# A change to a kernel

A Trainium2 kernel in raw Bass. Each change is traced through the code before it is run; then its result is given, and at the end why.

## The inputs

From the reference program:

~~~python
D_MODEL = 1024
BATCH = 1
SEQ = 512
DEPTH = 1
DEC_BATCH = 8
DEC_SEQ = 8
PAST_LEN = 4096
PAGE_SIZE = 128
RET_HEADS = 4
RET_DK = 128
RET_DV = 128
GLA_HEADS = 4
GLA_DK = 64
GLA_DV = 128
GLA_GATE_RANK = 16
GLA_GATE_NORM = 16.0
CHUNK = 64
ROPE_BASE = 10000.0
N_EXPERTS = 64
TOP_K = 8
N_GROUPS = 8
TOPK_GROUPS = 4
EXPERT_FF = 256
SHARED_FF = 256
ROUTED_SCALE = 2.5
MOE_BLOCK = 128
EPS = 1e-6
RET_QK_W = RET_HEADS * RET_DK
RET_V_W = RET_HEADS * RET_DV
GLA_QK_W = GLA_HEADS * GLA_DK
GLA_V_W = GLA_HEADS * GLA_DV
MIX_W = RET_V_W + GLA_V_W
IN_WIDTHS = (RET_QK_W, RET_QK_W, RET_V_W, RET_V_W,
             GLA_QK_W, GLA_QK_W, GLA_V_W, GLA_V_W, GLA_GATE_RANK)
IN_W = sum(IN_WIDTHS)
IN_SPLITS = tuple(int(s) for s in np.cumsum(IN_WIDTHS)[:-1])
kernel_name = "hybrid_retention_gla_moe_step"
_drawn_inputs = setup_inputs
def setup_inputs(seed: int = 0) -> dict:
    key = jax.random.key(seed)
    ks = jax.random.split(key, 32)
    f32 = jnp.float32
    def nrm(k, shape, scale):
        return jax.random.normal(k, shape, f32) * scale
    L = DEPTH
    D = D_MODEL
    return {
        "x_prompt": nrm(ks[0], (BATCH, SEQ, D), 1.0),
        "x_sample": nrm(ks[1], (DEC_BATCH, DEC_SEQ, D), 1.0),
        "state_ret": nrm(ks[2], (L, DEC_BATCH, RET_HEADS, RET_DK, RET_DV), 0.5),
        "state_gla": nrm(ks[3], (L, DEC_BATCH, GLA_HEADS, GLA_DK, GLA_DV), 1.0),
        "c_prompt": nrm(ks[4], (BATCH, D), 1.0),
        "c_sample": nrm(ks[5], (DEC_BATCH, D), 1.0),
        "w_ada": nrm(ks[6], (L, D, 6 * D), 0.2 * D ** -0.5),
        "b_ada": nrm(ks[7], (L, 6 * D), 0.02),
        "norm_pre_mix": 1.0 + nrm(ks[8], (L, D), 0.05),
        "norm_post_mix": 1.0 + nrm(ks[9], (L, D), 0.05),
        "norm_pre_ffn": 1.0 + nrm(ks[10], (L, D), 0.05),
        "norm_post_ffn": 1.0 + nrm(ks[11], (L, D), 0.05),
        "w_in": nrm(ks[12], (L, D, IN_W), D ** -0.5),
        "gla_gate_up": nrm(ks[13], (L, GLA_GATE_RANK, GLA_QK_W), GLA_GATE_RANK ** -0.5),
        "gla_gate_bias": nrm(ks[14], (L, GLA_QK_W), 0.1),
        "ret_norm_w": 1.0 + nrm(ks[15], (L, RET_HEADS, RET_DV), 0.05),
        "ret_norm_b": nrm(ks[16], (L, RET_HEADS, RET_DV), 0.02),
        "gla_norm_w": 1.0 + nrm(ks[17], (L, GLA_HEADS, GLA_DV), 0.05),
        "w_out": nrm(ks[18], (L, MIX_W, D), MIX_W ** -0.5),
        "w_router": nrm(ks[19], (L, D, N_EXPERTS), D ** -0.5),
        "router_bias": nrm(ks[20], (L, N_EXPERTS), 0.01),
        "w_exp_gate": nrm(ks[21], (L, N_EXPERTS, D, EXPERT_FF), D ** -0.5),
        "w_exp_up": nrm(ks[22], (L, N_EXPERTS, D, EXPERT_FF), D ** -0.5),
        "w_exp_down": nrm(ks[23], (L, N_EXPERTS, EXPERT_FF, D), EXPERT_FF ** -0.5),
        "w_sh_gate": nrm(ks[24], (L, D, SHARED_FF), D ** -0.5),
        "w_sh_up": nrm(ks[25], (L, D, SHARED_FF), D ** -0.5),
        "w_sh_down": nrm(ks[26], (L, SHARED_FF, D), SHARED_FF ** -0.5),
    }
def setup_inputs(seed=0):
    import zlib
    import numpy as np
    out = dict(_drawn_inputs(seed))
    spreads = {}
    factors = {'norm_post_mix': 6.328,
     'norm_pre_ffn': 2.808,
     'norm_post_ffn': 8.0,
     'ret_norm_w': 6.888,
     'ret_norm_b': 8.0,
     'gla_norm_w': 5.802}
    for name, (base, spread) in spreads.items():
        noise = np.random.default_rng([zlib.crc32(name.encode()), seed]).standard_normal(out[name].shape)
        drawn = base * np.exp(spread * noise) if base else spread * noise
        out[name] = jnp.asarray(drawn.astype(out[name].dtype))
    for name, factor in factors.items():
        out[name] = (out[name] * factor).astype(out[name].dtype)
    return out
~~~

## The kernel

This version passes the check below. Parts that the changes do not touch are left out, as marked.

~~~python
import concourse.bass as bass
from concourse import mybir
from concourse.alu_op_type import AluOpType as ALU
from contextlib import ExitStack
import numpy as np
F32 = mybir.dt.float32
F32R = mybir.dt.float32r
BF16 = mybir.dt.bfloat16
I32 = mybir.dt.int32
U32 = mybir.dt.uint32
ACT = mybir.ActivationFunctionType
AX = mybir.AxisListType
P = 128
D = 1024
KT = D // P
SEQ, SB, SS = 512, 8, 8
NS = SB * SS
N = SEQ + NS
PT = SEQ // P
NT = PT + 1
ROWS = [P] * PT + [NS]
H, DK, GK, DV, RANK = 4, 128, 64, 128, 16
HP = H // 2
CH = 64
NCH = SEQ // CH
RET_W, GK_W = H * DK, H * GK
# ... lines 27 to 31 left out
C_GA = C_GG + RET_W
IN_W = C_GA + RANK
# ... lines 34 to 39 left out
NCOND = 1 + SB
CG = 32
# ... lines 42 to 51 left out
AHEAD = 5
GATHER_AHEAD = 4
SPLIT = 7
PARTS = ((0, 4), (4, SPLIT))
XQ = 128
INFO = 6
# ... lines 58 to 71 left out
CONST_W = _width
FIRST_W = _consts["ones"][0]
MOD0 = CONST_W
PROJ0 = MOD0 + 6 * D
WORK0 = PROJ0 + NT * IN_W
HT0 = WORK0 + 10752
# ... lines 78 to 112 left out
    half = DK // 2
# ... lines 114 to 129 left out
    put("selp", np.tile(np.eye(CG)[:, [0] * P], (4, 1)))
# ... lines 131 to 138 left out
def hybrid_step(nc, x_prompt, x_sample, state_ret, state_gla, c_prompt, c_sample, w_ada, b_ada, norm_pre_mix,
# ... lines 140 to 143 left out
    with ctx:
# ... lines 145 to 148 left out
        def over_arena(name, at, shape, dt=F32R):
            with nc.sbuf_tensor(name + "_from", [P, at], F32), nc.sbuf_tensor(name, shape, dt) as t:
                return t
        GW = 300
        NG = IN_W // GW
# ... lines 154 to 160 left out
        down_lo = over_arena("down_lo", MOD0 + FK * D, [P, FK, D])
        actT_hi = over_arena("actT_hi", MOD0 + 2 * FK * D, [P, 2, FK, T])
        actT_lo = over_arena("actT_lo", MOD0 + 2 * FK * D + 2 * FK * T, [P, 2, FK, T])
        gu_hi = [over_arena(f"gu_hi{n}", at, [P, 2, SPLIT, FF]) for n, at in enumerate((WORK0 + W_COLS[0] + W_COLS[1], HT0))]
        gu_lo = [over_arena(f"gu_lo{n}", at, [P, 2, KT, FF]) for n, at in enumerate(GU_AT)]
        w_gu = [over_arena(f"w_gu{n}", at, [P, 2, KT, FF], F32) for n, at in enumerate(GU_AT)]
        POS0 = PROJ0 + 10 * D
# ... lines 168 to 175 left out
        def region(at, *dims, rows=P, start=0):
            n = int(np.prod(dims))
            v = arena[start:start + rows, at:at + n]
            if len(dims) == 2:
                return v.rearrange("p (a b) -> p a b", a=dims[0])
            if len(dims) == 3:
                return v.rearrange("p (a b c) -> p a b c", a=dims[0], b=dims[1])
            if len(dims) == 4:
                return v.rearrange("p (a b c d) -> p a b c d", a=dims[0], b=dims[1], c=dims[2])
            return v
        def K(name, rows=P):
            o, n = _consts[name]
            return arena[0:rows, o:o + n]
        ident = K("ident")
        proj = region(PROJ0, NT, IN_W)
        hT = region(HT0, KT, N)
        cond = region(_consts["dret"][0] + D, D, rows=NCOND)
        NC1 = KT // 2
        w_mod1 = [region(PROJ0 + n * KT * 512, KT, 512) for n in range(3)]
        xT = region(PROJ0 + 3 * KT * 512, KT, N)
        mod1 = [region(PROJ0 + 3 * KT * 512 + KT * N + n * 512, 512) for n in range(2)]
        assert 3 * KT * 512 + KT * N + 2 * 512 <= NT * IN_W
# ... lines 198 to 209 stand in the diff
        x_pair = region(HT0, 2, D)
        assert WORK0 + 3 * KT * GW == WORK0 + 7200 and 4800 + D <= 6 * D and KT * (SEQ + 2 * NS) == 5 * D
        x_buf = region(WORK0 + 8192, 2, D)
        w_in_buf = region(WORK0, KT, GW)
# ... lines 214 to 218 left out
        sq_junk2 = region(PROJ0 + 6 * D, D)
        bc2_tmp = region(PROJ0 + 5 * D, D)
# ... lines 221 to 228 left out
        rot = region(WORK0 + 8192, 4, 2 * H * 64)
        qkT = region(HT0, 2 * H, N)
        pr = region(WORK0 + 2048, 2, 1280)
        PR_OFF = [0, 512, 896, 1152]
        pr_s = region(WORK0 + 4608, NS, rows=NS)
        qm_r = region(WORK0 + 4672, SB, NS)
        qg_r = region(WORK0 + 5184, NS)
        v_by_seq = region(WORK0 + 5248, SB, DV, rows=NS)
        ret_out = region(WORK0 + 6272, H, DV)
        gated = [region(at, 2, GK_W) for at in (WORK0, WORK0 + 512, WORK0 + 1024, WORK0 + 1536, WORK0 + 10240)]
        glT = region(WORK0 + 2560, 3, HP, P)
        p_gla = region(WORK0 + 3328, H, P)
        s_gla = region(WORK0 + 3840, NCH + 1, HP, DV)
        z_buf = region(WORK0 + 6784, NT, GK_W)
        ex = region(WORK0 + 6784, 4, GK_W)
        softplus = region(WORK0 + 8064, NT, GK_W)
# ... lines 245 to 264 left out
        def small(*dims, rows=P):
            at = small_at[0]
# ... lines 267 to 306 left out
        ps = ctx.enter_context(nc.psum_tensor("ps", [P, 8, 512], F32))
        xT_ps = ps[:, 4:6, :].rearrange("p b (q n) -> p (b q) n", n=XQ)[:, :, 0:T]
        s_const = sem("consts_in")
        s_cond = sem("cond_in")
        s_rows = sem("rows_first_sample_rows_and_gla_state_in")
        s_small = sem("small_in")
        s_wada = [sem(f"w_ada_in{n}") for n in range(4)]
        s_ada = sem("w_ada_used")
# ... lines 315 to 319 left out
        s_fold = sem("mod_folded")
# ... lines 321 to 329 left out
        s_wlo = sem("w_in_low_ready")
# ... lines 331 to 336 left out
        s_pj_ev = sem("proj_prompt_ready")
        s_pjh = sem("proj_sample_half_ready")
        s_pjs = sem("proj_sample_ready")
# ... lines 340 to 448 left out
        D_BANK, END_BANK = 7, 1
# ... lines 450 to 461 left out
        @block.sync
        def _(sp):
# ... lines 464 to 469 stand in the diff
                sp.dma_start(w_in_buf, win[:, :, bass.ds(g * GW, GW)]).then_inc(s_win, 16)
            for t in range(2):
                sp.dma_start(x_tile[t], tok_rows(x_prompt, x_sample, t)).then_inc(s_x[t], 16)
            sp.dma_start(x_pair, x_prompt[0, 2 * P:4 * P, :].rearrange("(t p) d -> p t d", p=P)).then_inc(s_fx, 16)
            sp.dma_start(x_tile[PT][0:NS], tok_rows(x_prompt, x_sample, PT)).then_inc(s_rows, 16)
            sp.dma_start(first_rows.rearrange("p a k -> p (a k)"), norm_pre_mix[:, :]).then_inc(s_rows, 16)
            load_mod1(0)
            win = w_in[0].rearrange("(k p) n -> p k n", p=P)
            load_win(0)
# ... lines 479 to 482 left out
            sp.wait_ge(s_wlo, 1)
            load_win(1)
            sp.wait_ge(s_ss, NT)
            sp.wait_ge(s_hT, NT + KT)
            sp.wait_ge(s_hTl, NT + 2 * NC1)
            sp.dma_start(arena[:, FIRST_W:CONST_W], consts[:, FIRST_W:CONST_W]).then_inc(s_const, 16)
            sp.dma_start(gate_up[:, :], gla_gate_up[0]).then_inc(s_small, 16)
# ... lines 490 to 513 stand in the diff
            mod_row = mod_rows.rearrange("(g c r) n -> g r c n", g=2, c=4)
            mod_all = mod_rows.rearrange("(c r) n -> r c n", c=8)
            def load_w_out(k, n, s):
                sp.dma_start(w_out_buf[:, k:k + n], w_out[0, k * P:(k + n) * P].rearrange("(k p) n -> p k n", p=P)).then_inc(s, 16)
# ... lines 518 to 548 stand in the diff
            sp.wait_ge(s_mst, 16)
            sp.dma_start(bc2[:, 0:2].rearrange("p a (c n) -> p (a c) n", n=512), mod_row[0, 0:1].broadcast_to([P, 4, 512])).then_inc(s_bc2, 16)
            for i in range(14, 16):
                load_mod2(i)
# ... lines 553 to 559 left out
            store_mod2(1)
# ... lines 561 to 563 left out
            sp.dma_start(bc2[:, 2].rearrange("p (c n) -> p c n", n=512), mod_row[1, 0:1, 0:2].broadcast_to([P, 2, 512])).then_inc(s_bc2, 16)
# ... lines 565 to 573 left out
            for n, w in enumerate((w_sh_gate, w_sh_up)):
                sp.dma_start(w_sh[:, :, n * FF:(n + 1) * FF],
                             w[0].rearrange("(p k) f -> p k f", k=KT)).then_inc(s_rows, 16)
            sp.dma_start(w_sh_down_buf, w_sh_down[0].rearrange("(p k) d -> p k d", k=FK)).then_inc(s_rows, 16)
            sp.wait_ge(s_mt, 6)
            for b in range(SB):
                sp.dma_start(bc2_sample[b * SS:(b + 1) * SS].rearrange("p a (c n) -> p (a c) n", n=512),
                             mod_all[1 + b:2 + b, 0:6].broadcast_to([SS, 6, 512])).then_inc(s_bcg, 16)
# ... lines 582 to 628 left out
            sp.dma_start(bcg2[0].rearrange("p (c n) -> p c n", n=512), mod_row[1, 0:1, 2:4].broadcast_to([P, 2, 512])).then_inc(s_bcg, 16)
            for b in range(SB):
                sp.dma_start(bcg2[1][b * SS:(b + 1) * SS].rearrange("p (c n) -> p c n", n=512),
                             mod_row[1, 1 + b:2 + b, 2:4].broadcast_to([SS, 2, 512])).then_inc(s_bcg, 16)
            last = last_turn(sp)
# ... lines 634 to 638 left out
            def rank_rows(to, first, k, t):
                sp.dma_start(to[0:ROWS[t], 0:k], by_rank[t * P:t * P + ROWS[t], first:first + k]).then_inc(s_yb[t], 16)
            load_down(last * U + RING, RING, True)
            sp.wait_ge(s_free, last * U + 2)
            for t in range(2):
                sp.wait_ge(s_gu, last * U + (t + 1))
                rank_rows(ranks_low[t], 0, 4, t)
            load_down(last * U + 3, 3, True)
            for t in range(2, NT):
                if t == 2:
                    sp.wait_ge(s_gu, last * U + 3)
# ... lines 650 to 652 left out
            sp.wait_ge(s_gu, last * U + 4)
            for rows, buf in kept(N, shared):
                sp.dma_start(buf, rows).then_inc(s_bcg, 16)
            sp.wait_ge(s_free, last * U + 4)
            sp.wait_ge(s_dlo, last * U + 3)
# ... lines 658 to 660 left out
            sp.wait_ge(s_y, last * U + U)
# ... lines 662 to 673 left out
        def _(g):
            steps = [0]
            def step(ins):
                steps[0] += 1
                ins.then_inc(s_g, 1)
                g.wait_ge(s_g, steps[0])
# ... lines 680 to 734 left out
            last = last_turn(g)
# ... lines 736 to 739 left out
            g.wait_ge(s_ys[U - 1], 16 * last + 16)
# ... lines 741 to 746 left out
        def _(a):
            steps = [0]
            def step(ins):
                steps[0] += 1
                ins.then_inc(s_a, 1)
                a.wait_ge(s_a, steps[0])
# ... lines 753 to 757 left out
            a.sem_inc(s_pj_ev, PT)
# ... lines 759 to 761 left out
            def square(t):
# ... lines 763 to 767 left out
                else:
                    a.wait_ge(s_rows, 32)
# ... lines 770 to 772 left out
            def xT_first_half(t):
                R = ROWS[t]
                a.wait_ge(s_tr, 2 * t + 1)
                a.activation(xT[:, 0:4, t * P:t * P + R], ps[:, 2 * (t % 2)].rearrange("p (k r) -> p k r", k=4)[:, :, 0:R],
                             ACT.Copy).then_inc(s_hT, 1)
# ... lines 778 to 782 left out
            def hT_high_part(c):
                a.wait_ge(s_fold, c + 1)
                if c == 0:
                    a.wait_ge(s_hT, NT)
                    a.wait_ge(s_hTl, NT)
                for k in (2 * c, 2 * c + 1):
                    a.activation(hT_hi[:, k, 0:SEQ], xT[:, k, 0:SEQ], ACT.Identity, scale=scale1[:, k, 0:1], bias=shift1[:, k, 0:1]).then_inc(s_hT, 1)
            square(0)
            square(1)
            square(2)
            xT_first_half(0)
            square(3)
            xT_first_half(1)
            square(4)
            for t in range(2, NT):
                xT_first_half(t)
            for c in range(NC1):
                mod1_rows(c)
                hT_high_part(c)
                if c == 0:
                    high_part(0, 0)
            def projected(g):
                for t in range(PT):
                    a.wait_ge(s_pj, g * NT + (t + 1))
                    a.activation(proj[0:ROWS[t], t, bass.ds(g * GW, GW)], ps[0:ROWS[t], t, 0:GW],
                                 ACT.Copy).then_inc(s_pj_ev, 1)
            high_part(1, 1)
            projected(0)
            with a.Fori(1, NG // 2) as i:
# ... lines 812 to 814 left out
            projected(NG - 1)
# ... lines 816 to 973 left out
            def gate_up_high(j, b, part, turns):
# ... lines 975 to 977 left out
                ks = slice(*PARTS[part])
                a.activation(gu_hi[b % RING][:, :, ks], w_gu[b % U][:, :, ks], ACT.Copy).then_inc(s_ghi, 1)
# ... lines 980 to 1024 left out
            last = last_turn(a)
            with a.Fori(0, last) as i:
                turn(i, False)
            turn(last, True)
# ... lines 1029 to 1034 left out
        def _(v):
            steps = [0]
            def step(ins):
                steps[0] += 1
                ins.then_inc(s_v, 1)
                v.wait_ge(s_v, steps[0])
            def mark(ins, s, k):
                ins.then_inc(s, 1)
                v.wait_ge(s, k)
# ... lines 1044 to 1052 left out
            def mod1_fold(c):
                ks = slice(2 * c, 2 * c + 2)
                cols = ps[:, 7, P + c * 4 * NCOND:P + (c + 1) * 4 * NCOND].rearrange("p (a k c) -> p a k c", a=2, k=2)
                def wide(n):
                    return first_rows[:, n, ks].unsqueeze(2).broadcast_to([P, 2, NCOND])
                v.wait_ge(s_mod_T, c + 1)
                step(v.tensor_tensor(scale1[:, ks], cols[:, 1], wide(1), ALU.add))
                step(v.tensor_tensor(shift1[:, ks], cols[:, 0], wide(0), ALU.add))
                mark(v.scalar_tensor_tensor(out=scale1[:, ks], in0=scale1[:, ks], scalar=1.0, in1=wide(2), op0=ALU.add, op1=ALU.mult), s_fold, c + 1)
            def hT_low_part(c):
                ks = slice(2 * c, 2 * c + 2)
                if c == 0:
                    v.wait_ge(s_hT, NT)
                    v.wait_ge(s_hTl, NT)
                for k in (2 * c, 2 * c + 1):
                    o = v.tensor_scalar(hT_full[:, k], xT[:, k, 0:SEQ], scale1[:, k, 0:1], shift1[:, k, 0:1], ALU.mult, ALU.add)
                step(o)
                v.wait_ge(s_hT, NT + 2 * c + 2)
                v.tensor_tensor(hT_lo[:, ks], hT_full[:, ks], hT_hi[:, ks, 0:SEQ].bitcast(F32), ALU.subtract).then_inc(s_hTl, 1)
                h = xT[:, ks, SEQ:N]
                h4 = h.rearrange("p k (b s) -> p k b s", b=SB)
                by_token = [a[:, ks, 1:NCOND].unsqueeze(3).broadcast_to([P, 2, SB, SS]) for a in (scale1, shift1)]
                step(v.tensor_tensor(h4, h4, by_token[0], ALU.mult))
                step(v.tensor_tensor(h4, h4, by_token[1], ALU.add))
                step(v.tensor_copy(hT_sample[:, ks, 0:NS], h))
                v.tensor_tensor(hT_sample[:, ks, NS:2 * NS], h, hT_sample[:, ks, 0:NS].bitcast(F32), ALU.subtract).then_inc(s_hTl, 1)
            def low_part(g, b):
                v.wait_ge(s_whi, g + 1)
                v.tensor_tensor(w_lo[b][:, :, :], w_in_buf, w_hi[b][:, :, :].bitcast(F32), ALU.subtract).then_inc(s_wlo, 1)
            def sample_projected(g):
# ... lines 1083 to 1086 left out
                v.tensor_tensor(to, to, ps[NS:2 * NS, PT, 0:GW], ALU.add).then_inc(s_pjs, 1)
            v.sem_inc(s_pjs, 1)
            step(v.memset(condT_wide, 0.0))
            v.wait_ge(s_cT, 1)
            v.tensor_copy(condT_wide[:, :, 0:NCOND], ps[:, 7, 0:KT * NCOND].rearrange("p (k c) -> p k c", k=KT)).then_inc(s_cTs, 1)
            step(v.tensor_copy(condT[:, :, :], ps[:, 7, 0:KT * NCOND].rearrange("p (k c) -> p k c", k=KT)))
# ... lines 1093 to 1096 left out
                x_scaled(t)
            xT_second_half(PT - 1)
            xT_second_half(PT)
            v.wait_ge(s_rows, 32)
            for c in range(NC1):
                mod1_fold(c)
                hT_low_part(c)
                if c == 0:
                    low_part(0, 0)
            low_part(1, 1)
# ... lines 1107 to 1119 stand in the diff
                lo, hi = qk[:, :, 0], qk[:, :, 1]
                c = K("cos", R)[:, t * 64:(t + 1) * 64].unsqueeze(1).broadcast_to([R, 2 * H, 64])
                s = K("sin", R)[:, t * 64:(t + 1) * 64].unsqueeze(1).broadcast_to([R, 2 * H, 64])
# ... lines 1123 to 1125 left out
                step(v.tensor_tensor(lo, r4[0], r4[1], ALU.subtract))
                mark(v.tensor_tensor(hi, r4[2], r4[3], ALU.add), s_rot, t + 1)
            with v.Fori(0, 2) as i:
                for b in range(2):
                    sample_projected(i * 2 + b)
                    low_part(i * 2 + (b + 2), b)
# ... lines 1132 to 1137 stand in the diff
                    rotate(g - 6)
            for g in range(NG - 2, NG):
                sample_projected(g)
            v.wait_ge(s_pj_ev, (NG + 1) * PT)
            v.wait_ge(s_pjs, NG + 1)
            v.wait_ge(s_small, 16 * 4)
            for t in range(NT):
# ... lines 1145 to 1147 left out
                kp = K("kpow", R)[:, t * H:(t + 1) * H].unsqueeze(2).broadcast_to([R, H, DK])
                mark(v.tensor_tensor(kk, kk, kp, ALU.mult), s_ks, t + 1)
            v.wait_ge(s_gat, 1)
            step(v.tensor_copy(gaT[:, 0:SEQ], ps[0:RANK, 7, 0:SEQ]))
            mark(v.tensor_copy(gaT[:, SEQ:N], ps[0:RANK, 6, 0:NS]), s_gate, 1)
            def gate_logits():
                bias = gate_bias[:, :].unsqueeze(1).broadcast_to([P, 2, GK_W])
# ... lines 1155 to 1159 left out
            def log_gates():
                v.wait_ge(s_l, 2)
                for part in ((slice(0, P), slice(0, PT)), (slice(0, NS), PT)):
                    v.scalar_tensor_tensor(out=ls_buf[part], in0=z_buf[part], scalar=0.0, in1=softplus[part],
                                           op0=ALU.min, op1=ALU.subtract).then_inc(s_ls, 1)
            def gate_qk(t):
# ... lines 1166 to 1172 left out
                mark(v.tensor_tensor(k, k, ex[0:R, 1], ALU.mult), s_gm, t + 1)
# ... lines 1174 to 1243 left out
            def state_step(i):
                h, half = i // 2, i % 2
                rows, hp = slice((h % 2) * GK, (h % 2 + 1) * GK), h // 2
                st = s0_gla[rows, half * 4:half * 4 + 4, hp, :]
                step(v.tensor_tensor(st, st, dec_s[rows, hp, half * 4:half * 4 + 4].unsqueeze(2).broadcast_to([GK, 4, DV]), ALU.mult))
                v.wait_ge(s_gkv, i + 1)
                mark(v.tensor_tensor(st, st, ps[rows, GKV_BANK[i]].rearrange("p (b v) -> p b v", b=4), ALU.add), s_gkve, i + 1)
# ... lines 1251 to 1253 left out
            for t in range(NT):
# ... lines 1255 to 1257 left out
                if t == PT:
                    v.wait_ge(s_gte, 2 * NT)
                    for hp in range(HP):
                        mark(v.tensor_tensor(qm_g[:, hp], glT[:, 2, hp, 0:NS].unsqueeze(1).broadcast_to([P, SB, NS]),
                                             K("seq_cols").rearrange("p (b n) -> p b n", b=SB), ALU.mult), s_qm, hp + 1)
                v.wait_ge(s_gs, t + 1)
                m = K("maskg", P) if t < PT else K("maskg_s", NS)
                for odd in range(2):
                    o = v.tensor_tensor(p_gla[0:R, odd:H:2, 0:R],
                                        ps[0:R, GS_BANK[odd]].rearrange("p (h r) -> p h r", h=H)[:, odd:H:2, 0:R],
                                        m.unsqueeze(1).broadcast_to([R, HP, R]), ALU.mult)
                    if odd:
                        mark(o, s_gp, t + 1)
# ... lines 1271 to 1274 left out
                if t < PT:
                    v.wait_ge(s_kv, t + 1)
                    for c in range(2):
                        n = 2 * t + c
                        for hp in range(HP):
                            o = v.scalar_tensor_tensor(
# ... lines 1281 to 1292 stand in the diff
            v.wait_ge(s_go, PT + H)
            step(v.memset(taken[:, PT, :], 0.0))
# ... lines 1295 to 1297 left out
            for c, name in enumerate(("tok_high", "tok_low")):
                step(v.tensor_copy(inf[:, 0:E, :, c], K(name).unsqueeze(1).broadcast_to([P, E, NT])))
# ... lines 1300 to 1302 left out
            def residual(t):
# ... lines 1304 to 1313 left out
                else:
                    for half in range(2):
                        c = slice(half * 512, half * 512 + 512)
                        step(v.scalar_tensor_tensor(out=x1[0:R, t, c], in0=ps[half * NS:(half + 1) * NS, half], scalar=rstd[0:R, 1, t:t + 1],
                                                    in1=rows[0:R, 0, c], op0=ALU.mult, op1=ALU.mult))
                mark(v.tensor_tensor(x1[0:R, t], x1[0:R, t], x_buf[0:R, t % 2], ALU.add), s_x1, t + 1)
# ... lines 1320 to 1433 left out
            def slot_info(j, b):
                v.wait_ge(s_info, j + 1)
                at = INFO * j if isinstance(j, int) else j * INFO
                v.tensor_copy(slot_info_kept[0:T, bass.ds(at, INFO)], ps[0:T, 7, 0:INFO]).then_inc(s_kept, 1)
# ... lines 1438 to 1440 left out
            def row_and_weight(j, b):
                v.wait_ge(s_idx, j + 1)
                at = INFO * j if isinstance(j, int) else j * INFO
                v.tensor_reduce(slot_w[0:T, b:b + 1], slot_info_kept[0:T, bass.ds(at + 3, 3)], AX.X, ALU.add).then_inc(s_wt, 1)
# ... lines 1445 to 1458 left out
            def gate_up_low(j, b, part):
                v.wait_ge(s_ghi, j * 2 + (part + 1))
                ks = slice(*PARTS[part])
# ... lines 1462 to 1489 left out
            def turn(i, is_last):
                for b in range(U):
                    if not is_last or b + AHEAD < U:
                        at = slot_at(i * U + (b + AHEAD))
# ... lines 1494 to 1534 left out
            last = last_turn(v)
# ... lines 1536 to 1547 left out
        def _(pe):
            pe.wait_ge(s_const, 16)
            pe.wait_ge(s_silu, 1)
            for k in range(KT):
                o = pe.transpose(ps[:, 7, k * NCOND:(k + 1) * NCOND], cond[:, k * P:(k + 1) * P], ident[0:NCOND, 0:NCOND])
            o.then_inc(s_cT, 1)
            pe.wait_ge(s_cTs, 1)
            def mod1_product(c):
                pe.wait_ge(s_wada[c], 16)
                if c >= 2:
                    pe.wait_ge(s_mod_ev, c - 1)
                for k in range(KT):
                    q = k % 4
                    o = pe.matmul(ps[q * CG:(q + 1) * CG, 5 + c % 2], condT_wide[:, k, :], w_mod1[c % 3][:, k], start=(k < 4), stop=(k >= 4))
                o.then_inc(s_mod, 1)
            def mod1_columns(c):
                pe.wait_ge(s_mod_ev, c + 1)
                for m in range(4):
                    at = P + (c * 4 + m) * NCOND
                    o = pe.matmul(ps[:, 7, at:at + NCOND], mod1[c % 2][:, m * P:(m + 1) * P], K("sum4")[:, 0:NCOND], start=True, stop=True)
                o.then_inc(s_mod_T, 1)
# ... lines 1569 to 1578 left out
            def x_tile_transposed(t):
                R = ROWS[t]
                pe.wait_ge(s_h, t + 1)
                for half in range(2):
                    if t >= 2:
                        pe.wait_ge((s_hT, s_hTl)[half], t - 1)
                    for k in range(4):
                        kk = 4 * half + k
                        o = pe.transpose(ps[:, 2 * (t % 2) + half, k * P:k * P + R], x_tile[t][0:R, kk * P:(kk + 1) * P], ident[0:R, 0:R])
                    o.then_inc(s_tr, 1)
            def project_first(c):
                for k in (2 * c, 2 * c + 1):
                    pe.wait_ge(s_hT, NT + 2 * c + 2)
                    pe.wait_ge(s_hTl, NT + 2 * c + 1)
                    for t in range(PT):
                        cols = slice(t * P, (t + 1) * P)
                        for n, (x, w) in enumerate(((hT_hi, w_hi[0]), (hT_hi, w_lo[0]), (hT_lo, w_hi[0]))):
                            o = pe.matmul(ps[:, t, 0:GW], x[:, k, cols], w[:, k], start=(k == 0 and n == 0), stop=(k == KT - 1 and n == 2))
                        if k == KT - 1:
                            o.then_inc(s_pj, 1)
                    pe.wait_ge(s_hTl, NT + 2 * c + 2)
                    for n, w in enumerate((w_hi[0], w_lo[0])):
                        o = pe.matmul(ps[:, PT, 0:GW], hT_sample[:, k], w[:, k], start=(k == 0 and n == 0), stop=(k == KT - 1 and n == 1))
                if c == NC1 - 1:
                    o.then_inc(s_pj, 1)
            def project(g, b, t):
                if t == PT:
                    pe.wait_ge(s_pjs, g + 1)
                    for k in range(KT):
                        for n, w in enumerate((w_hi[b], w_lo[b])):
                            o = pe.matmul(ps[:, t, 0:GW], hT_sample[:, k], w[:, k], start=(k == 0 and n == 0), stop=(k == KT - 1 and n == 1))
                    o.then_inc(s_pj, 1)
                    return
                pe.wait_ge(s_pj_ev, g * PT + (t + 1))
                cols = slice(t * P, t * P + ROWS[t])
                for k in range(KT):
                    for n, (x, w) in enumerate(((hT_hi, w_hi[b]), (hT_hi, w_lo[b]), (hT_lo, w_hi[b]))):
                        o = pe.matmul(ps[0:ROWS[t], t, 0:GW], x[:, k, cols], w[:, k],
                                      start=(k == 0 and n == 0), stop=(k == KT - 1 and n == 2))
                o.then_inc(s_pj, 1)
            for t in range(NT):
                x_tile_transposed(t)
            mod1_product(0)
            mod1_columns(0)
            mod1_product(1)
            pe.wait_ge(s_wlo, 1)
            mod1_columns(1)
            project_first(0)
            mod1_product(2)
            mod1_columns(2)
            project_first(1)
            mod1_product(3)
            mod1_columns(3)
            project_first(2)
            project_first(3)
# ... lines 1634 to 1661 stand in the diff
            for t in range(NT):
                pe.wait_ge(s_rot, t + 1)
                transpose_rows(lambda k: proj[0:ROWS[t], t, k * P:(k + 1) * P], t, 0, s_rtr, s_qkT, 4)
            for t in range(NT):
                bank, at = (7, t * P) if t < PT else (6, 0)
                o = pe.transpose(ps[0:RANK, bank, at:at + ROWS[t]], proj[0:ROWS[t], t, C_GA:C_GA + RANK], ident[0:ROWS[t], 0:ROWS[t]])
# ... lines 1668 to 1670 left out
            def gate_products():
                pe.wait_ge(s_gate, 1)
                for t in range(NT):
                    bank, at = (6 + t // 2, t % 2 * GK_W) if t < PT else (END_BANK, 0)
                    o = pe.matmul(ps[0:ROWS[t], bank, at:at + GK_W], gaT[:, t * P:t * P + ROWS[t]], gate_up[:, :], start=True, stop=True)
                    if t % 2 or t == PT:
                        o.then_inc(s_z, 1)
            def decay_products(t):
# ... lines 1679 to 1685 left out
                pe.matmul(d[:, 0:GK_W], K("gmid" + sfx, R), ls, start=True, stop=True)
                pe.matmul(d[:, GK_W:2 * GK_W], K("gcum" + sfx, R), ls, start=True, stop=True)
                pe.matmul(end[0:R, 0:GK_W], K("gend" + sfx, R), ls, start=True, stop=True)
                nc_ = 2 if t < PT else SB
                for hp in range(HP):
                    o = pe.matmul(end[:, GK_W + hp * nc_:GK_W + (hp + 1) * nc_], ls[:, hp * P:(hp + 1) * P],
                                  K("chunk" + sfx, R), start=True, stop=True)
                o.then_inc(s_gx, 1)
            for h in range(H):
# ... lines 1695 to 1705 left out
                pe.matmul(ps[0:NS, 2, DV:DV + NS], qkT[:, 2 * h + 1, SEQ:N], qkT[:, 2 * h, SEQ:N], start=True, stop=True).then_inc(s_rsc, 1)
# ... lines 1707 to 1718 left out
                for I in range(PT):
                    for J in range(I + 1):
                        at = PR_OFF[J] + (I - J) * P
# ... lines 1722 to 1761 left out
                        o = pe.transpose(ps[:, 3 + n, w * P:w * P + R], src[:, n * P:(n + 1) * P], ident[0:R, 0:R])
                    o.then_inc(s_gt, 1)
# ... lines 1764 to 1770 stand in the diff
                for h in range(H):
                    rows, hp = slice((h % 2) * GK, (h % 2 + 1) * GK), h // 2
                    o = pe.matmul(ps[0:R, GS_BANK[h % 2], h * P:h * P + R], glT[rows, 1, hp, 0:R], glT[rows, 0, hp, 0:R], start=True, stop=True)
                o.then_inc(s_gs, 1)
                if t < PT:
                    if t:
                        pe.wait_ge(s_sg, 2 * t)
                    for c in range(2):
                        crow = slice(c * CH, (c + 1) * CH)
                        if c:
                            o.then_inc(s_rowtile, 1)
                            mod_piece()
                            pe.wait_ge(s_rowtile, t + 1)
                        for h in range(H):
                            at = (c * HP + h // 2) * DV
                            o = pe.matmul(ps[h % 2 * GK:(h % 2 + 1) * GK, 6, at:at + DV], gated[t][crow, 1, h * GK:(h + 1) * GK],
# ... lines 1787 to 1797 stand in the diff
                if t:
                    pe.wait_ge(s_goe, t)
# ... lines 1800 to 1803 left out
                if t == PT:
# ... lines 1805 to 1808 left out
                    for b in range(SB):
                        for h in range(H):
                            rows, hp = slice((h % 2) * GK, (h % 2 + 1) * GK), h // 2
# ... lines 1812 to 1815 left out
                for h in range(H):
                    rows, hp = slice((h % 2) * GK, (h % 2 + 1) * GK), h // 2
# ... lines 1818 to 1829 left out
            def out_half(t, half):
                if half == 0:
                    pe.wait_ge(s_mte, 2 * t + 2)
                    if t == 1:
                        pe.wait_ge(s_fold, NC1 + 2)
# ... lines 1835 to 1935 left out
            state_mm(7)
            out_sample()
# ... lines 1938 to 1944 stand in the diff
            pe.wait_ge(s_h2T, 8)
            router(3)
# ... lines 1947 to 1957 left out
            for t in range(NT):
                for u in range(t):
                    pe.matmul(ps[:, 4, t * E:(t + 1) * E], K("ones"), taken[:, u], start=(u == 0), stop=False)
                pe.matmul(ps[:, 4, t * E:(t + 1) * E], K("before"), taken[:, t], start=(t == 0), stop=True)
            for t in range(NT):
                o = pe.matmul(ps[0:E, 4, NT * E:NT * E + 1], taken[:, t], K("ones")[:, 0:1], start=(t == 0), stop=(t == NT - 1))
# ... lines 1964 to 1966 left out
            pe.matmul(ps[0:E, 7, 300:301], K("upto", E), blocks_e[:, 1:2], start=True, stop=True).then_inc(s_pos, 1)
# ... lines 1968 to 1970 left out
            pe.matmul(ps[0:1, 7, 0:P], K("ones", E)[:, 0:1], in_reach, start=True, stop=True)
            pe.matmul(ps[0:1, 7, P:2 * P], blocks_e[:, 1:2], in_reach, start=True, stop=True)
            pe.matmul(ps[0:1, 7, 2 * P:2 * P + 1], blocks_e[:, 1:2], K("ones", E)[:, 0:1], start=True, stop=True).then_inc(s_pos, 1)
# ... lines 1974 to 2049 left out
            last = last_turn(pe)
# ... lines 2051 to 2053 left out
def kernel(**inputs):
# ... lines 2055 to 2064 left out
    first = [inputs["b_ada"][0, 0:D], inputs["b_ada"][0, D:2 * D], inputs["norm_pre_mix"][0]]
# ... lines 2066 to 2083 left out
~~~

## The check

Each version is built for the chip and then run in the instruction-level simulator with its race detector on. The run must end, and the outputs must be finite and agree with the reference within bounds. A version can fail by a data race, a semaphore race, a deadlock, NaN or inf, wrong values, a read of memory that it has not written, or a refusal by the build. The simulator fills memory that was never written with NaN and refuses most reads of bytes that still belong to an earlier tile.

## Change 1, to the kernel above

~~~diff
--- before.py
+++ after.py
@@ -198,12 +198,13 @@
         first_rows = region(_consts["dret_s"][0], 3, KT)
         scale1 = region(_consts["dret_s"][0] + 3 * KT, KT, NCOND)
         shift1 = region(_consts["dret_s"][0] + 3 * KT + KT * NCOND, KT, NCOND)
-        w_mod2 = [region(at, 4, 512) for at in (MOD0 + 2 * D, MOD0 + 4 * D, HT0, HT0 + 4 * N)]
-        mod2 = region(MOD0, 2, 512)
-        mod2_bias = region(MOD0 + D, 2, 512)
+        w_mod2_early = [region(PROJ0 + t * IN_W + IN_W - 4 * 512, 4, 512) for t in range(4)]
+        w_mod2 = [region(at, 4, 512) for at in (MOD0 + D, MOD0 + 3 * D, HT0, HT0 + 4 * N)]
+        mod2 = region(MOD0 + 5 * D, 2, 512)
+        mod2_bias = [region(WORK0 + 7200, 512), region(MOD0, 512)]
         OUT_ORDER, OUT_LAST = (0, 1, 4, 5, 6, 7, 2, 3), 2
-        MOD2_BANK = 2
-        MOD2_TURNS = (3, 3, 2, 4, 4)
+        MOD2_BANK = (5, 2)
+        MOD2_GROUPS = (3, 4)
         condT = sb("condT", [P, KT, NCOND])
         condT_wide = region(WORK0 + 10752 - KT * CG, KT, CG)
         x_tile = [region(at, D) for at in (WORK0 + 7200, WORK0 + 7200 + D, HT0, HT0 + D, MOD0 + 5 * D)]
@@ -464,6 +465,16 @@
             sp.dma_start(cond[0:1, :], c_prompt[:, :]).then_inc(s_cond, 16)
             sp.dma_start(cond[1:NCOND, :], c_sample[:, :]).then_inc(s_cond, 16)
             sp.dma_start(arena[:, 0:FIRST_W], consts[:, 0:FIRST_W]).then_inc(s_const, 16)
+            def load_mod2(i):
+                if i >= 4:
+                    sp.wait_ge(s_ada, i - 3)
+                g, k = i // KT, i % KT
+                sp.dma_start((w_mod2_early, w_mod2)[g][i % 4].rearrange("p c n -> p (c n)"),
+                             w_ada[0, k * P:(k + 1) * P, 2 * D + g * 2 * D:4 * D + g * 2 * D]).then_inc(s_wada[i % 4], 16)
+            def load_mod2_bias(g):
+                for c in range(4):
+                    sp.dma_start(mod2_bias[g][c * CG:c * CG + 1], b_ada[0:1, 2 * D:6 * D].rearrange("a (g c n) -> a g c n", g=2, c=4)[:, g, c])\
+                        .then_inc(s_rows, 16)
             def load_mod1(c):
                 sp.dma_start(w_mod1[c % 3].rearrange("p k n -> p (k n)"), w_ada_first[c]).then_inc(s_wada[c], 16)
             def load_win(g):
@@ -490,24 +501,29 @@
             sp.dma_start(gate_bias[:, :], gla_gate_bias[0:1, :].broadcast_to([P, GK_W])).then_inc(s_small, 16)
             sp.dma_start(w_router_buf[:, :, :], w_router[0].rearrange("(p k) e -> p k e", k=KT)).then_inc(s_small, 16)
             sp.dma_start(r_bias[:, :], router_bias[0:1, :].broadcast_to([P, E])).then_inc(s_small, 16)
-            with sp.Fori(2, NG) as g:
+            sp.wait_ge(s_pj_ev, 2 * PT)
+            sp.wait_ge(s_pjs, 2)
+            load_mod2(0)
+            load_mod2(1)
+            for g, c, w in ((0, 0, norm_post_mix), (1, 0, norm_pre_ffn), (1, 2, norm_post_ffn)):
+                for half in range(2):
+                    sp.dma_start(mod2[(c + half) * CG:(c + half + 1) * CG, g], w[0:1, half * 512:half * 512 + 512].broadcast_to([CG, 512]))\
+                        .then_inc(s_rows, 16)
+            load_mod2_bias(0)
+            sp.wait_ge(s_wlo, 3)
+            load_win(3)
+            load_mod2(2)
+            load_mod2(3)
+            sp.wait_ge(s_wlo, 4)
+            load_win(4)
+            for i in range(4, KT):
+                load_mod2(i)
+            with sp.Fori(5, NG) as g:
                 sp.wait_ge(s_wlo, g)
                 load_win(g)
             sp.wait_ge(s_pj, NG * NT)
             sp.dma_start(s0_ret, state_ret[0].rearrange("b h d v -> d b h v")).then_inc(s_st, 16)
-            for c in range(4):
-                sp.dma_start(mod2_bias[c * CG:c * CG + 1], b_ada[0:1, 2 * D:6 * D].rearrange("a (g c n) -> a g c n", g=2, c=4)[:, :, c])\
-                    .then_inc(s_rows, 16)
-            for g, c, w in ((0, 0, norm_post_mix), (1, 0, norm_pre_ffn), (1, 2, norm_post_ffn)):
-                for half in range(2):
-                    sp.dma_start(mod2[(c + half) * CG:(c + half + 1) * CG, g], w[0:1, half * 512:half * 512 + 512].broadcast_to([CG, 512]))\
-                        .then_inc(s_rows, 16)
-            def load_mod2(i):
-                if i >= 4:
-                    sp.wait_ge(s_ada, i - 3)
-                g, k = i // KT, i % KT
-                sp.dma_start(w_mod2[i % 4].rearrange("p c n -> p (c n)"),
-                             w_ada[0, k * P:(k + 1) * P, 2 * D + g * 2 * D:4 * D + g * 2 * D]).then_inc(s_wada[i % 4], 16)
+            load_mod2_bias(1)
             def store_mod2(g):
                 sp.wait_ge(s_fold, NC1 + 1 + g)
                 sp.dma_start(mod_rows[g * P:(g + 1) * P, :], mod2[:, g]).then_inc(s_mst, 16)
@@ -518,31 +534,29 @@
             def store_ret_state(h):
                 sp.wait_ge(s_rkve, 2 * h + 2)
                 sp.dma_start(ret_s[0, :, h].rearrange("b d v -> d b v"), s0_ret[:, :, h, :]).then_inc(s_out, 16)
-            load_mod2(0)
-            load_mod2(1)
+            load_mod2(8)
+            load_mod2(9)
+            store_mod2(0)
             for h in range(H):
                 sp.dma_start(s0_gla[(h % 2) * GK:(h % 2 + 1) * GK, :, h // 2, :],
                              state_gla[0, :, h].rearrange("b d v -> d b v")).then_inc(s_rows, 16)
             store_ret_state(0)
             sp.wait_ge(s_ro, 2)
             sp.wait_ge(s_rso, 4)
-            load_mod2(2)
+            load_mod2(10)
             for h in range(1, H - 1):
                 store_ret_state(h)
             sp.wait_ge(s_ro, H)
             sp.wait_ge(s_rso, 2 * H)
-            load_mod2(3)
+            load_mod2(11)
             sp.wait_ge(s_rste, 1)
             sp.dma_start(ret_p[0, 0].rearrange("h d v -> d h v"), ret_out).then_inc(s_st, 16)
             store_ret_state(H - 1)
             for n, w in enumerate((ret_norm_w, ret_norm_b, gla_norm_w)):
                 sp.dma_start(head_w[:, n], w.rearrange("a h v -> a (h v)").broadcast_to([P, RET_W])).then_inc(s_small, 16)
-            for i in range(4, 12):
-                load_mod2(i)
             sp.wait_ge(s_st, 16 * 2)
             sp.wait_ge(s_gm, NT)
             load_w_out(6, 2, s_wout)
-            store_mod2(0)
             for i in range(12, 14):
                 load_mod2(i)
             sp.wait_ge(s_out, 16 * H)
@@ -1107,13 +1121,13 @@
             v.wait_ge(s_const, 32)
             def mod_fold(g):
                 v.wait_ge(s_mod, NC1 + g + 1)
-                v.wait_ge(s_rows, 16 * (12 + H))
+                v.wait_ge(s_rows, 16 * (12, 16 + H)[g])
                 first, last = slice(0, 2 * CG), slice(2 * CG, P)
-                step(v.scalar_tensor_tensor(out=mod2[first, g], in0=ps[first, MOD2_BANK], scalar=float(g), in1=mod2[first, g], op0=ALU.add, op1=ALU.mult))
+                step(v.scalar_tensor_tensor(out=mod2[first, g], in0=ps[first, MOD2_BANK[g]], scalar=float(g), in1=mod2[first, g], op0=ALU.add, op1=ALU.mult))
                 if g == 0:
-                    mark(v.tensor_copy(mod2[last, g], ps[last, MOD2_BANK]), s_fold, NC1 + 1)
+                    mark(v.tensor_copy(mod2[last, g], ps[last, MOD2_BANK[g]]), s_fold, NC1 + 1)
                 else:
-                    mark(v.scalar_tensor_tensor(out=mod2[last, g], in0=ps[last, MOD2_BANK], scalar=0.0, in1=mod2[last, g], op0=ALU.add, op1=ALU.mult), s_fold, NC1 + 2)
+                    mark(v.scalar_tensor_tensor(out=mod2[last, g], in0=ps[last, MOD2_BANK[g]], scalar=0.0, in1=mod2[last, g], op0=ALU.add, op1=ALU.mult), s_fold, NC1 + 2)
             def rotate(t):
                 R = ROWS[t]
                 qk = proj[0:R, t, 0:2 * RET_W].rearrange("p (h c d) -> p h c d", h=2 * H, c=2)
@@ -1132,6 +1146,8 @@
             for g in range(6, NG):
                 sample_projected(g - 2)
                 low_part(g, g % 2)
+                if g == 6:
+                    mod_fold(0)
                 if g - 6 < NT:
                     v.wait_ge(s_pj_ev, (1 + (2 * RET_W - 1) // GW + 1) * PT)
                     v.wait_ge(s_pjs, 1 + (2 * RET_W - 1) // GW + 1)
@@ -1281,12 +1297,11 @@
                                 out=s_gla[:, n + 1, hp], in0=s_gla[:, n, hp], scalar=dec[:, hp, n:n + 1],
                                 in1=ps[:, 6, (c * HP + hp) * DV:(c * HP + hp + 1) * DV], op0=ALU.mult, op1=ALU.add)
                         mark(o, s_sg, n + 1)
-                    if t == 2:
-                        mod_fold(0)
+                    if t == PT - 1:
+                        mod_fold(1)
                     centre(t + 1)
                 if t:
                     heads(t - 1)
-            mod_fold(1)
             head_squares(PT)
             v_of_state(0)
             heads(PT)
@@ -1634,28 +1649,32 @@
             pe.wait_ge(s_wlo, 2)
             for t in range(NT):
                 project(1, 1, t)
-            with pe.Fori(1, NG // 2) as i:
-                for b in range(2):
-                    pe.wait_ge(s_wlo, 2 * i + b + 1)
-                    for t in range(NT):
-                        project(2 * i + b, b, t)
             mod_pieces = [0]
             def mod_piece():
                 i = mod_pieces[0]
                 mod_pieces[0] += 1
                 g, k = i // KT, i % KT
                 pe.wait_ge(s_wada[i % 4], 16 * (i // 4 + 2))
-                if i == KT:
-                    pe.wait_ge(s_fold, NC1 + 1)
                 for c in range(4):
-                    o = pe.matmul(ps[c * CG:c * CG + NCOND, MOD2_BANK], condT[:, k, :], w_mod2[i % 4][:, c], start=(k == 0), stop=False)
+                    o = pe.matmul(ps[c * CG:c * CG + NCOND, MOD2_BANK[g]], condT[:, k, :], (w_mod2_early, w_mod2)[g][i % 4][:, c], start=(k == 0), stop=False)
                 o.then_inc(s_ada, 1)
                 if k == KT - 1:
-                    pe.wait_ge(s_rows, 16 * (12 + H))
+                    pe.wait_ge(s_rows, 16 * (12, 16 + H)[g])
                     for c in range(4):
-                        o = pe.matmul(ps[c * CG:c * CG + NCOND, MOD2_BANK], K("selp")[c * CG:c * CG + 1, 0:NCOND], mod2_bias[c * CG:c * CG + 1, g],
+                        o = pe.matmul(ps[c * CG:c * CG + NCOND, MOD2_BANK[g]], K("selp")[c * CG:c * CG + 1, 0:NCOND], mod2_bias[g][c * CG:c * CG + 1],
                                       start=False, stop=True)
                     o.then_inc(s_mod, 1)
+            for g in range(2, 6):
+                pe.wait_ge(s_wlo, g + 1)
+                for t in range(NT):
+                    project(g, g % 2, t)
+                    if g in MOD2_GROUPS and t < PT:
+                        mod_piece()
+            with pe.Fori(3, NG // 2) as i:
+                for b in range(2):
+                    pe.wait_ge(s_wlo, 2 * i + b + 1)
+                    for t in range(NT):
+                        project(2 * i + b, b, t)
             pe.wait_ge(s_const, 32)
             pe.wait_ge(s_pj_ev, (NG + 1) * PT)
             pe.wait_ge(s_pjs, NG + 1)
@@ -1764,7 +1783,8 @@
             gla_transposed(0)
             for t in range(NT):
                 R = ROWS[t]
-                mod_piece()
+                if t < PT:
+                    mod_piece()
                 pe.wait_ge(s_gte, 2 * t + 2)
                 if t:
                     pe.wait_ge(s_gp, t)
@@ -1787,11 +1807,6 @@
                                           proj[crow, t, C_GV + h * DV:C_GV + (h + 1) * DV], start=True, stop=True)
                     o.then_inc(s_kv, 1)
                     gla_transposed(t + 1)
-                    for c in range(MOD2_TURNS[t] - 2):
-                        mod_piece()
-                else:
-                    for n in range(MOD2_TURNS[t] - 1):
-                        mod_piece()
                 pe.wait_ge(s_gp, t + 1)
                 if t == PT:
                     mixed_transposed(0)
@@ -1938,7 +1953,7 @@
             router(1)
             pe.wait_ge(s_gkve, 2 * H)
             h2_transposed(2)
-            pe.wait_ge(s_rows, 16 * (15 + H))
+            pe.wait_ge(s_rows, 16 * (19 + H))
             shared_gate_up(0)
             router(2)
             h2_transposed(3)
~~~

### Trace

1. The hunks in order.
- Layout: `w_mod2_early` is added (four slots in columns 1552 to 3600 of proj tiles 0 to 3). `w_mod2` moves to MOD0+D, MOD0+3D, HT0 and HT0+4N, `mod2` to MOD0+5D. `mod2_bias` becomes two 512-wide regions, WORK0+7200 and MOD0. `MOD2_BANK` becomes (5, 2).
- sync, first: `load_mod2` and `load_mod2_bias` are defined earlier (s_ada, s_wada, s_rows).
- sync, second: the loop `Fori(2, NG)` over `load_win` is replaced by waits, early mod2 loads, single `load_win` calls and `Fori(5, NG)` (s_pj_ev, s_pjs, s_wlo, s_win).
- sync, third: pieces 8 to 11 and `store_mod2(0)` are reordered.
- vector: `mod_fold` thresholds and banks change. `mod_fold(0)` moves to g == 6 and `mod_fold(1)` to t == PT-1.
- tensor: the `Fori(1, NG // 2)` is split. Groups 3 and 4 carry `mod_piece()`, and the GLA loop keeps two pieces per tile for t < PT. The s_rows wait becomes 19+H.

2. Early slots. IN_W is 4·512+2·256+2·512+16 = 3600, so GW = 300 gives NG = 12. Slot t is PROJ0 + 3600t + 1552 to 3600t + 3600. Group g evicts into columns 300g to 300g+300, so groups 0 to 4 stop at 1500 and group 5 (1500 to 1800) is the first overlap. Does group 5 land on a slot still being read? ACT evicts after `a.wait_ge(s_pj, g * NT + (t + 1))`, which the project of group 5 raises. That project stands after pieces 0 to 7 in the TensorE stream, and the Trainium skill's TensorE page says matmuls start and complete in program order. The overlap is ordered.

3. Earlier owners of those bytes are `w_mod1` (PROJ0 to +12288), `xT` (to +16896) and `mod1` (to +17920). Slot 3 spans 12352 to 14400, inside xT. The loads stand behind `sp.wait_ge(s_pj_ev, 2 * PT)`. `a.sem_inc(s_pj_ev, PT)` gives 4 and `projected(0)` gives 4 more. Group 0 needs s_hT at NT+8 and s_hTl at NT+8 in `project_first(3)`, and sync itself waits on both beforehand. The last xT readers are finished, so this closes.

4. Piece counts. Groups 3 and 4 give 4+4 = pieces 0 to 7. In the GLA loop each t < PT gives one at the top and one at `if c:`, so 8 more, 8 to 15. Piece 15 falls in t = 3, before `mod_fold(1)` at the same t on the vector queue. The wait `16 * (i // 4 + 2)` fits: the mod1 load put 16 on each s_wada, so piece 0 needs 32 and piece 4 needs 48. The reload of slot 0 (i = 4) waits for s_ada 1, which piece 0 raises, so two loads on one s_wada are never in flight together.

5. s_rows. Two loads come at first (sample rows, `first_rows`), then 6 norm halves and 4 bias rows: 12. Then come `load_mod2_bias(1)` with 4 and the GLA state with H: 16+H. The three shared-weight loads make 19+H, which matches the changed wait. Can the second bias fill the count of 12? It is issued after `sp.wait_ge(s_pj, NG * NT)`, and tensor passes its wait for 12 at piece 7, in group 4. It cannot.

6. Banks. Prompt projections hold banks 0 to 3 and the sample bank 4 (`ps[:, PT, ...]`). Group 0 of mod2 takes bank 5, last used by `mod1_product(1)` and `mod1_product(3)`. Their evacuation is forced by `pe.wait_ge(s_mod_ev, c + 1)` in `mod1_columns`, before project group 0 ends. Bank 2 for pieces 8 to 15 is what the GLA part used before. This is consistent as printed.

7. Sync queue: which w_in groups are loaded? Before the hunk stand `load_win(0)`, then `sp.wait_ge(s_wlo, 1)` and `load_win(1)`. The removed line is `with sp.Fori(2, NG) as g:` with body `sp.wait_ge(s_wlo, g)` and `load_win(g)`, covering g = 2 to 11. The new sequence is `sp.wait_ge(s_wlo, 3)`, `load_win(3)`, `sp.wait_ge(s_wlo, 4)`, `load_win(4)`, then `Fori(5, NG)` for 5 to 11. Is `load_win(2)` somewhere else? The added lines of the hunk, counted against its header (29 new lines: 3+18+4+1+3), contain none. Four lines are left out between `load_win(0)` and `sp.wait_ge(s_wlo, 1)`. They are unchanged, and the earlier version loaded group 2 in its loop. They also precede `load_win(1)`, which reuses the single `w_in_buf`, so group 2 cannot sit there. Group 2 is never loaded.

8. Consequence, run by hand. After `load_win(0)` and `load_win(1)`, s_win is 32. Vector raises s_wlo to 1 with `low_part(0, 0)` and to 2 with `low_part(1, 1)`. Its loop then runs `sample_projected(0)`, which brings s_pjs to 2, and `low_part(2, 0)`, which starts with `v.wait_ge(s_whi, g + 1)`, that is 3. s_whi 3 comes from ScalarE's high part of group 2, whose body is left out; it converts the third content of `w_in_buf`, and s_win is the signal for that content.
Sync passes `s_pj_ev` 8 and `s_pjs` 2, issues pieces 0 and 1, the norms and the bias, and stops at `sp.wait_ge(s_wlo, 3)`.

9. The cycle: s_wlo 3 needs `low_part(2, 0)`, which needs s_whi 3, which needs a third s_win increment (48). The only remaining issuer is `load_win(3)`, after the sync wait for s_wlo 3. TensorE stands at `pe.wait_ge(s_wlo, g + 1)` with g = 2, also 3. No other engine is printed loading w_in. Were the high part to go ahead without the load, group 2 would be converted from group 1's columns. A high part with no s_win wait would also have raced in the earlier version, which passed, so that wait must exist.

10. Remaining places. `mod_fold(0)` at g == 6 comes after s_mod from piece 7, which needs group 4, and sync's `load_win(5)` needs only s_wlo 5, so no second cycle appears there. `store_mod2(0)` waits for s_fold NC1+1 and sits after s_pj 60, reachable once `mod_fold(0)` is past. The new `mod2` place MOD0+5D is x_tile[4], consumed by the transposes; whether anything else lies there in the left-out layout is not shown.

11. Weighing. The missing load of group 2 stops sync, ScalarE, vector and tensor on every schedule, soon after group 0 is evicted. The early slots, counts and banks close in the printed lines. Any layout conflict hidden in the left-out lines is only possible, while the stall is certain. The forecast is a hang.

Verdict before the run: it deadlocks (chance of passing: 3 in 100).

### Result

The version deadlocked.

~~~text
DeadlockException: Deadlock detected!
simulate(): machine quiescent with 18 timeline(s) still parked — deadlock:
  core 0 I-1740: parked on SemWait { wait: SyncWait { sync_type: semaphore, id: 124, ant_name: Some("w_in_high_ready"), wait_mode: sem_ge_reg, wait_value: None, wait_reg: Some("DVE_tmp_1737") }, receive_overhead_ns: 7 }
  core 0 I-3936: parked on SemWait { wait: SyncWait { sync_type: semaphore, id: 125, ant_name: Some("w_in_low_ready"), wait_mode: sem_ge_imm, wait_value: Some(3), wait_reg: None }, receive_overhead_ns: 12 }
  core 0 I-614: parked on SemWait { wait: SyncWait { sync_type: semaphore, id: 177, ant_name: Some("head_vars"), wait_mode: sem_ge_imm, wait_value: Some(1), wait_reg: None }, receive_overhead_ns: 35 }
  core 0 I-6325: parked on SemWait { wait: SyncWait { sync_type: semaphore, id: 123, ant_name: Some("w_in_in"), wait_mode: sem_ge_reg, wait_value: None, wait_reg: Some("Activation_tmp_938") }, receive_overhead_ns: 4 }
[cut]
~~~

## Trying a fix

Step 7 found the missing `load_win(2)`. The message matches step 9: Activation parks on `w_in_in`, DVE on `w_in_high_ready`, and I-3936 on `w_in_low_ready` at 3. The load belongs behind `s_wlo` 2, before the new `s_pj_ev` wait, as in the old loop's first turn.

~~~diff
--- before.py
+++ after.py
@@ -502,4 +502,6 @@
             sp.dma_start(w_router_buf[:, :, :], w_router[0].rearrange("(p k) e -> p k e", k=KT)).then_inc(s_small, 16)
             sp.dma_start(r_bias[:, :], router_bias[0:1, :].broadcast_to([P, E])).then_inc(s_small, 16)
+            sp.wait_ge(s_wlo, 2)
+            load_win(2)
             sp.wait_ge(s_pj_ev, 2 * PT)
             sp.wait_ge(s_pjs, 2)
~~~

`low_part(1, 1)` raises `s_wlo` to 2 without needing group 2, so sync can refill `w_in_buf`, and the load brings `s_win` to 48. Groups 3 to 11 keep their own loads, one each. The new waits on group 0 do not depend on group 2. The remaining risk is an overlap or ordering fault of the moved mod2 regions in lines left out, which the stall would have hidden; the printed counts and banks agree. Chance of passing: 87 in 100.

The patched version passed the check.

The pass confirms that loading group 2 ends the stall, and no second fault showed on the simulator; the patched version was not run on a chip. The patch cures the fault. It gives up no part of the change: the early mod2 loads stay, and the added wait is the old loop's first. The pair could also stand directly before `sp.wait_ge(s_wlo, 3)`, since the waits on `s_pj_ev` and `s_pjs` do not need group 2.

## Why change 1 failed

The rule is that each content of the single buffer `w_in_buf` needs its own load, issued after the content before it is consumed and before any wait in the sync queue that needs its own consumption. It comes from the code's counts, and the runs confirm it. Before the change, `with sp.Fori(2, NG) as g:` issued each load behind the wait for `s_wlo` at `g`. A chip would be harmed: its engines wait on the same semaphores, and the Trainium skill's page on debugging hangs names an unsatisfiable set of semaphore waits as a usual cause of a hang.

The trace in hindsight. Steps 7 to 9 decided it: the list of `load_win` calls, then the circle through the wait for 3. Step 9 inferred ScalarE's `s_win` wait from left-out lines; the message settles it. Three statements in the trace are wrong, and none changes the verdict. Step 3 counts `mod1` among the earlier owners of the slots' bytes, but the last slot ends at PROJ0+14400 and `mod1` starts at PROJ0+16896. Step 10 says that `load_win(5)` needs only `s_wlo` 5, but sync must first pass the waits for `s_ada` 1 to 4 of `load_mod2(4)` to `load_mod2(7)`. Pieces 0 to 3 in group 3 raise those counts without group 5, so no cycle follows. Step 6 says that bank 5 was last used by `mod1_product(1)` and `mod1_product(3)`, but `ps[q * CG:(q + 1) * CG, 5 + c % 2]` puts products 0 and 2 in bank 5 and products 1 and 3 in bank 6. `mod1_columns` waits for `s_mod_ev` at `c + 1` for every c, so the step's ordering argument still holds for products 0 and 2. Step 10 left open whether anything else lies at MOD0+5D; the patched version passed with `mod2` there, so the check found no conflict.

To carry over. When a loop of loads is partly unrolled to slip other work in, list the indices issued before, between and after, and check that each index of the old range appears once; a missing load into a single buffer stalls the engine that counts its increments, and through it every engine that waits for that engine's work.
